# A change to a kernel

A Trainium2 kernel in raw Bass. Each change is traced through the code before it is run; then its result is given, and at the end why.

## The inputs

From the reference program:

~~~python
D_MODEL = 1024
BATCH = 1
SEQ = 512
DEPTH = 1
MEM_LEN = 256
HEAD_DIM = 64
ATTN_WIDTH = D_MODEL // 2
N_Q_HEADS = ATTN_WIDTH // HEAD_DIM
N_KV_HEADS = N_Q_HEADS // 4
Q_PER_KV = N_Q_HEADS // N_KV_HEADS
WINDOW = 128
BLOCK = 128
CONV_CH = D_MODEL // 4
CONV_WIDTH = 31
MEM_WIDTH = D_MODEL // 4
N_MEM_HEADS = MEM_WIDTH // HEAD_DIM
MIX_WIDTH = ATTN_WIDTH + CONV_CH + MEM_WIDTH
ROPE_THETA = 500000.0
ROPE_DIM = HEAD_DIM // 4
D_FF = 256 * math.ceil(8 * D_MODEL / 3 / 256)
EPS = 1e-6
Q_COLS = N_Q_HEADS * HEAD_DIM
KV_COLS = N_KV_HEADS * HEAD_DIM
GLU_COLS = 2 * CONV_CH
MQ_COLS = N_MEM_HEADS * HEAD_DIM
IN_COLS = Q_COLS + 2 * KV_COLS + GLU_COLS + MQ_COLS
SPLITS = [Q_COLS, Q_COLS + KV_COLS, Q_COLS + 2 * KV_COLS, Q_COLS + 2 * KV_COLS + GLU_COLS]
DEPTH_2 = 2
N_MIXERS = 2
N_HEADS = 16
N_KV_HEADS_2 = 4
GROUP = N_HEADS // N_KV_HEADS_2
IDX_HEADS = 8
IDX_DIM = 64
TOPK_MAX = 256
Q_BLOCK = 128
ROPE_THETA_2 = 10000.0
CONV_WIDTH_2 = 3
NORM_EPS = 1e-6
def setup_inputs(seed=0):
    out = dict(first_inputs(seed))
    for name, value in second_inputs(seed + 1).items():
        if name != "x":
            out[name + "_2"] = value
    return out
def setup_inputs(seed=0):
    import zlib
    import numpy as np
    out = dict(_drawn_inputs(seed))
    spreads = {}
    factors = {'g_q': 7.972,
     'g_k': 7.877,
     'sinks': 64.0,
     'b_dw': 3.859,
     'g_conv_ln': 2.918,
     'b_conv_ln': 8.0,
     'g_mem': 8.0,
     'g_mq': 8.0,
     'g_mk': 8.0,
     'norm1_g_2': 4.602,
     'norm2_g_2': 7.299,
     'attn_q_norm_g_2': 8.0,
     'attn_k_norm_g_2': 8.0,
     'idx_k_ln_g_2': 8.0,
     'idx_k_ln_b_2': 8.0}
    for name, (base, spread) in spreads.items():
        noise = np.random.default_rng([zlib.crc32(name.encode()), seed]).standard_normal(out[name].shape)
        drawn = base * np.exp(spread * noise) if base else spread * noise
        out[name] = __import__('jax').numpy.asarray(drawn.astype(out[name].dtype))
    for name, factor in factors.items():
        out[name] = (out[name] * factor).astype(out[name].dtype)
    return out
~~~

## The kernel

This version passes the check below. Parts that the changes do not touch are left out, as marked.

~~~python
import numpy as np
import concourse.bass as bass
from concourse import mybir
F32 = mybir.dt.float32
F32R = mybir.dt.float32r
BF16 = mybir.dt.bfloat16
I32 = mybir.dt.int32
ALU = mybir.AluOpType
ACT = mybir.ActivationFunctionType
AX = mybir.AxisListType
T = 512
NF = 22
NEG = -1.0e30
FLOOR = -3.0e38
KB = 1024
# ... lines 16 to 29 left out
class Line:
# ... lines 31 to 35 left out
    def wait(self, *marks):
# ... lines 37 to 46 left out
    def do(self, make, *marks):
        self.wait(*marks)
        self.n += 1
        self.items.append((make, self.sem, 1))
        return (self.sem, self.n)
    def go(self, make, *marks):
        self.wait(*marks)
        self.items.append((make, None, 0))
    def dma(self, slot, out, in_, *marks):
        self.wait(*marks)
# ... lines 57 to 71 left out
class Ring:
# ... lines 73 to 76 left out
    def take(self):
        i = self.n % len(self.tiles)
        self.n += 1
        return i, self.tiles[i], list(self.freed[i])
    def give(self, i, *marks):
        self.freed[i] = list(marks)
def two_blocks(nc, d, out_t, stage=99, dbg=None):
    f32r = lambda ap: ap.bitcast(F32)
    pe = Line(nc.alloc_semaphore("pe"))
    dv = Line(nc.alloc_semaphore("dv"))
    ac = Line(nc.alloc_semaphore("ac"))
    gp = Line(nc.alloc_semaphore("gp"))
# ... lines 89 to 95 left out
        at = top[0]
# ... lines 97 to 102 left out
    arena = top[0]
# ... lines 104 to 107 left out
    WH = [keep(f"wh{i}", [128, 1024], F32R) for i in range(NSPLIT)]
    WL = [keep(f"wl{i}", [128, 1024], F32R) for i in range(NSPLIT)]
    V = keep("vec", [128, NVEC], F32)
    C = keep("cst", [128, NCST], F32)
    tt = Ring([keep(f"t{i}", [128, T], F32) for i in range(4)])
# ... lines 113 to 124 left out
    SS = keep("ss", [128, 80], F32)
    RR = keep("rr", [128, 80], F32)
    small = keep("small", [128, 3, 40], F32)
    newt = keep("newt", [128, 32], F32)
# ... lines 129 to 132 left out
    ROPE1 = [keep(f"rope1_{i}", [128, 4, 16], F32) for i in range(6)]
    ROPE2 = [keep(f"rope2_{i}", [128, 4, 64], F32) for i in range(6)]
    assert top[0] <= 229344, top[0]
    def vec(name, a=0, n=1):
        s = VEC[name][0] + a
        return V[:, s:s + n]
    ident = C[:, 0:128]
    def at(name, shape, dtype, offset):
        return nc.alloc_sbuf_tensor_at("s_" + name, shape, dtype, offset=offset)
    PS = nc.alloc_psum_tensor("ps", [128, 8, 512], F32)
# ... lines 143 to 209 left out
    def prep(number):
        while len(w_ready) <= number and st["prep"] < len(stream):
# ... lines 212 to 221 left out
            else:
# ... lines 223 to 225 left out
                m1 = ac.do(lambda e, raw=raw, s=s, n=n: e.activation(WH[s][:, 0:n], raw[:, 0:n], ACT.Copy),
# ... lines 227 to 232 left out
    def take(ahead=NSPLIT - 1):
        w = st["used"]
        st["used"] += 1
        prep(w + ahead)
        marks, s = w_ready[w]
        return w, WH[s], WL[s], marks
    def mm3(out, a, b, start, stop, mark=False):
# ... lines 240 to 261 left out
    class Norm:
# ... lines 263 to 266 left out
        def add(self, m, mark, src=None):
# ... lines 268 to 272 left out
            sq = ac.do(lambda e: e.activation(t[:, :], src, ACT.Square), mark, was)
# ... lines 274 to 285 left out
        def finish(self, eps=1e-6, scale=1.0 / 1024):
            i, t, sq = self.last
# ... lines 288 to 321 left out
    def project(w, bank, xin, rhs_pair, nk=8, beside=None):
        i, wh, wl, marks = w
        pe.wait(marks, free[bank])
        for k in range(nk):
            pe.wait(xin[k])
            if beside is not None and k == 6:
                beside()
# ... lines 329 to 334 left out
    def project2(banks, xin):
        units = [take(NSPLIT - 1), take(NSPLIT - 2)]
        for (i, wh, wl, marks), bank in zip(units, banks):
            pe.wait(marks, free[bank])
        for k in range(8):
            pe.wait(xin[k])
            out = []
            for (i, wh, wl, marks), bank in zip(units, banks):
                out.append(mm3(PS[:, bank, :], (wh[:, k * 128:(k + 1) * 128], wl[:, k * 128:(k + 1) * 128]),
                               nx(k), k == 0, k == 7, mark=(k == 7)))
        for (i, wh, wl, marks), m in zip(units, out):
            w_done[i] = m
        return out
    def ffn(xin, post, rmark_fn, tail, norm, beside={}):
        rmark = None
        hm = []
        was = h_free[0]
        waiting = []
        def out_of_psum(j, gb, ub, mg, mu, rmark):
            i, t, tw = tt.take()
            if post:
                a = dv.do(lambda e: e.tensor_tensor(t[:, :], PS[:, gb, :], RB[:, :], ALU.mult), mg, rmark, tw)
                free[gb] = [a]
                a = ac.do(lambda e: e.activation(t[:, :], t[:, :], ACT.Silu), a)
            else:
                a = ac.do(lambda e: e.activation(t[:, :], PS[:, gb, :], ACT.Silu), mg, tw)
# ... lines 361 to 363 left out
            h = ac.do(lambda e: e.activation(HH[:, j, :], t[:, :], ACT.Copy), a, was)
            l = dv.do(lambda e: e.tensor_tensor(HL[:, j, :], t[:, :], f32r(HH[:, j, :]), ALU.subtract), a, h, was)
            tt.give(i, h, l)
            hm.append([h, l])
        for j in range(NF):
# ... lines 369 to 371 left out
            else:
                mg = project(take(), gb, xin, nx)
                rb = []
                if rmark_fn is not None and j == 1:
                    mark_rc = rmark_fn()
                    mu = project(take(), ub, xin, nx, beside=lambda: rb.append(to_rb(mark_rc)))
# ... lines 378 to 387 left out
            if j in beside:
                beside[j]()
        n_free[:] = [last]
        for m in range(8):
            bank = 4 + m % 2
            for a, b in ((0, 8), (8, 15), (15, 22)):
                i, wh, wl, marks = take()
                pe.wait(marks, free[bank])
# ... lines 396 to 409 left out
    def tail1(norm, gname):
        def tail(m, bank, mark):
            i, t, tw = tt.take()
            a = dv.do(lambda e: e.scalar_tensor_tensor(t[:, :], PS[:, bank, :], 0.5, RB[:, :],
                                                       ALU.mult, ALU.mult), mark, tw)
            free[bank] = [a]
            a = dv.do(lambda e: e.tensor_tensor(X[:, m, :], X[:, m, :], t[:, :], ALU.add), a, x_read[m])
            tt.give(i, a)
# ... lines 418 to 425 left out
    x_read = [[] for _ in range(8)]
# ... lines 427 to 432 left out
    def angles(p, nf, invf, C, S):
        n = 4 * nf
        i1, t1, w1 = tt.take()
        i2, t2, w2 = tt.take()
# ... lines 437 to 448 left out
        c = ac.do(lambda e: e.activation(v2, v1, ACT.Sin, scale=0.5), a)
# ... lines 450 to 453 left out
        tt.give(i1, s, c)
        tt.give(i2, c1, c2)
        return [c1, c2, s1, s]
    def with_gain(nf, C, S, g, CG, SG, mark):
        full = lambda v: v.unsqueeze(1).to_broadcast([128, 4, v.shape[1]])
        a = gp.do(lambda e: e.tensor_tensor(CG[:, :, :], C[:, :, :], full(g), ALU.mult), mark, m_v)
        b = gp.do(lambda e: e.tensor_tensor(SG[:, :, 0:nf], S[:, :, 0:nf], full(g[:, nf:2 * nf]), ALU.mult))
        c = gp.do(lambda e: e.tensor_tensor(SG[:, :, nf:2 * nf], S[:, :, nf:2 * nf], full(g[:, 0:nf]), ALU.mult))
        return [a, b, c]
    def rope(x, C, S, nf, mark, tables, q=None):
        q = q or dv
        i1, t1, w1 = tt.take()
        i2, t2, w2 = tt.take()
        n = 1
        for k in x.shape[1:]:
            n *= k
        if len(x.shape) == 4:
            form = dict(h=x.shape[2], f=x.shape[3])
            v1 = t1[:, 0:n].rearrange("p (b h f) -> p b h f", **form)
            v2 = t2[:, 0:n].rearrange("p (b h f) -> p b h f", **form)
            f = lambda t: t.unsqueeze(2).to_broadcast([128, x.shape[1], x.shape[2], t.shape[2]])
        else:
            v1 = t1[:, 0:n].rearrange("p (h f) -> p h f", f=x.shape[2])
            v2 = t2[:, 0:n].rearrange("p (h f) -> p h f", f=x.shape[2])
            f = lambda t: t.unsqueeze(1).to_broadcast([128, x.shape[1], t.shape[1]])
        lo, hi = slice(0, nf), slice(nf, 2 * nf)
        a = q.do(lambda e: e.tensor_tensor(v1, x, f(C), ALU.mult), mark, tables, w1)
        b = q.do(lambda e: e.tensor_tensor(v2[..., lo], x[..., hi], f(S[..., lo]), ALU.mult), w2)
        c = q.do(lambda e: e.tensor_tensor(v2[..., hi], x[..., lo], f(S[..., hi]), ALU.mult))
        m = q.do(lambda e: e.tensor_tensor(x, v1, v2, ALU.add), a, b, c)
# ... lines 484 to 499 stand in the diff
            i, t, w = tt.take()
            sq = ac.do(lambda e, a=a, k=k, t=t: e.activation(t[:, 0:k * 64], x[:, a * 64:(a + k) * 64], ACT.Square),
                       mark, w)
            s = dv.do(lambda e, a=a, k=k, t=t: e.tensor_reduce(
                ss[:, a:a + k], t[:, 0:k * 64].rearrange("p (h f) -> p h f", f=64), AX.X, ALU.add), sq)
# ... lines 505 to 511 stand in the diff
            m = pe.do(lambda e, src=src, col=col: e.transpose(PS[0:src.shape[1], bank, col:col + 128], src, ident))
        return m
    def two_parts(hi, lo, src, mark, was=None, scale=None, bank=None):
        if scale is None:
            a = ac.do(lambda e: e.activation(hi, src, ACT.Copy), mark, was)
            b = dv.do(lambda e: e.tensor_tensor(lo, src, f32r(hi), ALU.subtract), a, was)
        else:
            a = ac.do(lambda e: e.activation(hi, src, ACT.Copy, scale=scale), mark, was)
            b = dv.do(lambda e: e.scalar_tensor_tensor(lo, src, scale, f32r(hi), ALU.mult, ALU.subtract), a, was)
        if bank is not None:
            free[bank] = [b]
        return [a, b]
# ... lines 524 to 536 left out
    m_rope1, m_rope2 = [], []
    def tables1():
        R = ROPE1
        m = angles(0, 8, C[:, 384:392], R[0], R[1])
        m_rope1.extend([m, with_gain(8, R[0], R[1], vec("gq_r", 0, 16), R[2], R[3], m),
                        with_gain(8, R[0], R[1], vec("gk_r", 0, 16), R[4], R[5], m)])
    def tables2():
        R = ROPE2
        m = angles(1, 32, C[:, 392:424], R[0], R[1])
        m_rope2.extend([m, with_gain(32, R[0], R[1], vec("gq2", 0, 64), R[2], R[3], m),
                        with_gain(32, R[0], R[1], vec("gk2", 0, 64), R[4], R[5], m)])
    ffn(list(xin), True, nn.finish, tail1(n2, "g_mix"), n2, {3: tables1, 6: tables2})
    norm = n2
    def finish():
# ... lines 551 to 554 left out
        with nc.Block() as block:
            @block.sync
            def _(e):
                sp.emit(e)
            @block.tensor
            def _(e):
                pe.emit(e)
            @block.vector
            def _(e):
                dv.emit(e)
            @block.scalar
            def _(e):
                ac.emit(e)
            @block.gpsimd
            def _(e):
                gp.emit(e)
    if stage <= 1:
        return finish()
    def softmax_rows(P, heads, nk, read, bias, den, rd, marks, extra=None):
        pm = []
        for h in heads:
            pm.append(ac.do(lambda e, h=h: e.activation(P[:, h, nk], read(h)[0], ACT.Exp, bias=bias[:, h:h + 1],
                                                        accum_out=den[:, h:h + 1], **read(h)[1]), marks))
        return pm
    def normalise(P, heads, nk, rd, mark):
        return [gp.do(lambda e, h=h: e.tensor_scalar(P[:, h, nk], P[:, h, nk], rd[:, h:h + 1], 0.0,
                                                     ALU.mult, ALU.add), mark) for h in heads]
    def run(scores, turns, products, lag):
        scores, turns = list(scores), list(turns)
        order = []
        while len(scores) > 2 or (scores and not turns):
            order.append(scores.pop(0))
            if products and len(products) + len(turns) > lag:
                order.append(None)
            if len(order) >= 4:
                break
        while scores or turns:
            if turns:
                order.append(turns.pop(0))
            if scores:
                order.append(scores.pop(0))
        for f in order:
            if f is None:
                if products:
                    products.pop(0)()
                continue
            f()
            while len(products) > lag:
                products.pop(0)()
    kraw = at("kraw", [128, 4, 128], F32, arena + 48 * KB)
    qraw = at("qraw", [128, 4, 512], F32, arena + 40 * KB)
    mqraw = at("mqraw", [128, 4, 256], F32, arena + 50 * KB)
    mkraw = at("mkraw", [128, 2, 256], F32, arena + 54 * KB)
    memraw = at("memraw", [128, 8, 256], F32, arena)
    qTh = at("qth", [128, 4, T], F32R, arena)
    qTl = at("qtl", [128, 4, T], F32R, arena + 8 * KB)
    kTh = at("kth", [128, T], F32R, arena + 16 * KB)
    kTl = at("ktl", [128, T], F32R, arena + 18 * KB)
    mqTh = at("mqth", [128, 2, T], F32R, arena + 20 * KB)
    mqTl = at("mqtl", [128, 2, T], F32R, arena + 24 * KB)
    mkTh = at("mkth", [128, 2, 256], F32R, arena + 28 * KB)
    mkTl = at("mktl", [128, 2, 256], F32R, arena + 30 * KB)
    Vh = at("vh", [128, 4, 128], F32R, arena + 32 * KB)
    Vl = at("vl", [128, 4, 128], F32R, arena + 34 * KB)
    MVh = at("mvh", [128, 2, 256], F32R, arena + 36 * KB)
    MVl = at("mvl", [128, 2, 256], F32R, arena + 38 * KB)
    PTh = [at(f"pth{i}", [128, 512], F32R, arena + (40 + 4 * i) * KB) for i in range(4)]
    PTl = [at(f"ptl{i}", [128, 512], F32R, arena + (42 + 4 * i) * KB) for i in range(4)]
    YH = at("yh", [128, 8, T], F32R, arena + 56 * KB)
    YL = at("yl", [128, 8, T], F32R, arena + 72 * KB)
# ... lines 625 to 631 stand in the diff
    was = h_free[0]
    xin1 = list(xin)
# ... lines 634 to 640 stand in the diff
        if c == 0:
            mark_rc = norm.finish()
            rb = []
            ma = project(take(), 1, xin1, nx, beside=lambda: rb.append(to_rb(mark_rc)))
            rmark = rb[0]
        else:
            ma = project(take(), 3, xin1, nx)
        i, t, tw = tt.take()
        gb, ab = 2 * c, 2 * c + 1
        a = dv.do(lambda e, t=t, gb=gb: e.tensor_tensor(t[:, :], PS[:, gb, :], RB[:, :], ALU.mult), mg, rmark, tw)
        free[gb] = [a]
        a = ac.do(lambda e, t=t: e.activation(t[:, :], t[:, :], ACT.Sigmoid), a)
        a = dv.do(lambda e, t=t: e.tensor_tensor(t[:, :], t[:, :], RB[:, :], ALU.mult), a)
        a = dv.do(lambda e, t=t, c=c, ab=ab: e.tensor_tensor(HPAD[:, c, 30:542], PS[:, ab, :], t[:, :], ALU.mult),
                  a, ma, was)
# ... lines 656 to 702 stand in the diff
        for m in range(8):
            g = vec("g_mem", m)
            src = memraw[:, m, :]
            a = ac.do(lambda e, m=m, g=g, src=src: e.activation(memh[:, m, :], src, ACT.Copy, scale=g), m_mem, was)
            b = dv.do(lambda e, m=m, g=g, src=src: e.scalar_tensor_tensor(
                meml[:, m, :], src, g, f32r(memh[:, m, :]), ALU.mult, ALU.subtract), a, was)
            mem_m.append([a, b])
            if m == 0:
                macc[:] = [ac.do(lambda e, src=src: e.activation(ACC[:, 0:256], src, ACT.Square), acc_free)]
            else:
                i, t, tw = tt.take()
                sq = ac.do(lambda e, t=t, src=src: e.activation(t[:, 0:256], src, ACT.Square), tw)
                macc[:] = [gp.do(lambda e, t=t: e.tensor_tensor(ACC[:, 0:256], ACC[:, 0:256], t[:, 0:256], ALU.add),
                                 sq, macc)]
                tt.give(i, macc)
            yield
    memory = mem_steps()
    def bg(n, other=0, pool=0):
        for _ in range(n):
            next(conv, None)
        for _ in range(other):
# ... lines 724 to 731 stand in the diff
            kk = min(per, 8 - k)
            for q in range(kk):
                pe.wait(xmarks[k])
                w = (wh[:, q * cols:(q + 1) * cols], wl[:, q * cols:(q + 1) * cols])
                for b in range(nblk):
                    if k == 0:
                        pe.wait(free[banks[b]])
                    m = mm3(PS[:, banks[b], 0:cols], xpair(k, b), w, k == 0, k == 7,
                            mark=(b == nblk - 1 and q == kk - 1))
                k += 1
            w_done[i] = m
            if beside is not None:
                beside(u)
        return m
# ... lines 746 to 748 left out
    mk_ = token_major(4, (4, 5, 6, 7), nxb, xin1, 4, 512, 2, beside=lambda u: bg(5, 2, 1))
    km, vm, mqm = [], [], []
    for b in range(4):
        r = rc[:, b:b + 1]
        km.append(ac.do(lambda e, b=b, r=r: e.activation(kraw[:, b, :], PS[:, 4 + b, 0:128], ACT.Copy, scale=r),
                        mk_, was))
        mqm.append(ac.do(lambda e, b=b, r=r: e.activation(mqraw[:, b, :], PS[:, 4 + b, 256:512], ACT.Copy, scale=r),
                         was))
# ... lines 757 to 769 stand in the diff
        for b in range(2):
            m = pe.do(lambda e, b=b: e.matmul(PS[:, 6, b:b + 1], ACC[:, b * 128:(b + 1) * 128], ones[:, :],
                                              start=True, stop=True))
        acc_free[:] = [m]
        a = dv.do(lambda e: e.tensor_scalar(SS[:, 64:66], PS[:, 6, 0:2], 1.0 / 1024, 1e-6, ALU.mult, ALU.add), m)
# ... lines 775 to 783 stand in the diff
    for b in range(4):
        a = ac.do(lambda e, b=b: e.activation(qraw[:, b, :], PS[:, b, :], ACT.Copy, scale=rc[:, b:b + 1]), mq_, was)
        free[b] = [a]
# ... lines 787 to 828 stand in the diff
        pp.give(i, n_free)
    t_bank = Ring([4, 5])
    o_bank = Ring([6, 7])
    small_free = [[], [], []]
    m_ns = dv.do(lambda e: e.tensor_scalar(nsink[:, :], vec("sinks", 0, 8), -1.0, None, ALU.mult), m_v)
    class Step:
# ... lines 835 to 840 stand in the diff
        st_.s, st_.pi, st_.was_p = pp.take()
        st_.P = PP[st_.pi]
        st_.o = st_.s % 3
        st_.small = lambda j, n: small[:, st_.o, 8 * j:8 * j + n]
        st_.ms = {}
        return st_
    def window(n):
        st_ = new_step()
# ... lines 849 to 854 left out
        def maxima(pair):
            for i in (2 * pair, 2 * pair + 1):
                for g in range(2):
                    e_ = 2 * i + g
                    m = dv.do(lambda e, i=i, g=g, e_=e_: e.tensor_tensor_reduce(
                        P[:, e_, nk], PS[:, 2 * g + i // 2, i % 2 * 256 + c0:i % 2 * 256 + 256], C[:, 128 + c0:384],
                        rq[:, n * 8 + e_:n * 8 + e_ + 1], FLOOR, ALU.add, ALU.max, mx[:, e_:e_ + 1]),
                        st_.ms[2 * (i | 1) + g], m_rq8, m_c, st_.was_p, small_free[st_.o])
                    tops.append(m)
                    free[2 * g + i // 2] = [m]
        def rest():
            b = dv.do(lambda e: e.scalar_tensor_tensor(nm, mx, -1.0, nsink[:, :], ALU.mult, ALU.min), tops, m_ns)
            c = dv.do(lambda e: e.tensor_tensor(sk, vec("sinks", 0, 8), nm, ALU.add), b)
# ... lines 868 to 873 left out
        def score(i):
            def f():
                pe.wait(kT, qT[i])
                for g in range(2):
# ... lines 878 to 882 left out
                    st_.ms[2 * i + g] = mm3(
                        PS[:, bank, a + c0:a + 256], (qTh[rows, i, blk(n)], qTl[rows, i, blk(n)]),
                        (kTh[rows, k0:(n + 1) * 128], kTl[rows, k0:(n + 1) * 128]), True, True, mark=True)
# ... lines 886 to 890 left out
        def turn(g, c, first, last):
            def f():
                if first:
                    st_.ob = o_bank.take()[1]
                bank_t = t_bank.take()[1]
                m = transposes(bank_t, [(P[:, 2 * i + g, c * 128:(c + 1) * 128], i * 128) for i in range(4)], st_.pm)
                if g == 1 and last:
                    pp.give(st_.pi, m)
                    p_last.append(m)
                k, kk, pw = pt.take()
                parts = two_parts(PTh[kk][:, :], PTl[kk][:, :], PS[:, bank_t, :], m, pw, bank=bank_t)
                ob = st_.ob
                def product():
                    pe.wait(parts, vm)
                    if first:
                        pe.wait(free[ob])
                    kb = n - 1 + c
                    m = mm3(PS[:, ob, :], (Vh[:, kb, :], Vl[:, kb, :]), (PTh[kk][:, :], PTl[kk][:, :]),
                            first, last, mark=True)
                    pt.give(k, m)
                    if last:
                        rows = slice(64 * g, 64 * g + 64)
                        src = PS[rows, ob, :].rearrange("p (i t) -> p i t", i=4)
                        ym[n].append(two_parts(YH[rows, 0:4, blk(n)], YL[rows, 0:4, blk(n)], src, m, mem_used,
                                               bank=ob))
                products.append(product)
            return f
        chunks = (1,) if n == 0 else (0, 1)
        st_.scores = [score(i) for i in range(4)]
        st_.turns = [turn(g, c, c == chunks[0], c == chunks[-1]) for g in range(2) for c in chunks]
        return st_
    def memory_step(n):
        st_ = new_step()
        P = st_.P
        mx, nm, den, rd = (st_.small(j, 4) for j in range(4))
        r = rmq[:, n * 4:n * 4 + 4]
        nk = slice(0, 256)
        def rest():
# ... lines 929 to 933 left out
            a = dv.do(lambda e: e.scalar_tensor_tensor(pair(nm), pair(mx), -1.0, rgp, ALU.mult, ALU.mult), a, m_rmq8)
            pm = []
            for h in range(4):
                j = h % 2 * 2 + h // 2
                pm.append(ac.do(lambda e, h=h, j=j: e.activation(
                    P[:, h, :], PS[:, b0 + j // 2, j % 2 * 256:j % 2 * 256 + 256], ACT.Exp, bias=nm[:, j:j + 1],
                    scale=r[:, h:h + 1], accum_out=den[:, h:h + 1]), a, st_.was_p))
# ... lines 941 to 944 left out
        def score(p):
            def f():
                if p == 0:
                    st_.b0 = 2 * (s_bank.take()[1])
                pe.wait(mqT[p], mkT[0])
                for g in range(2):
# ... lines 951 to 954 left out
                    st_.ms[2 * p + g] = mm3(
                        PS[:, bank, p * 256:p * 256 + 256], (mqTh[rows, p, blk(n)], mqTl[rows, p, blk(n)]),
                        (mkTh[rows, p, :], mkTl[rows, p, :]), True, True, mark=True)
# ... lines 958 to 960 left out
        def turn(c):
            def f():
# ... lines 963 to 965 left out
                bank_t = t_bank.take()[1]
                m = transposes(bank_t, [(P[:, h, blk(c)], h * 128) for h in range(4)], st_.pm)
                if c == 1:
                    pp.give(st_.pi, m)
                    p_last.append(m)
                k, kk, pw = pt.take()
                parts = two_parts(PTh[kk][:, :], PTl[kk][:, :], PS[:, bank_t, :], m, pw, bank=bank_t)
# ... lines 973 to 976 left out
                def product():
                    pe.wait(mvm, free[ob])
                    for p in range(2):
                        for c in range(2):
                            k, kk, parts = pts[c]
                            pe.wait(parts)
                            m = mm3(PS[:, ob, p * 256:p * 256 + 256], (MVh[:, c, blk(p)], MVl[:, c, blk(p)]),
                                    (PTh[kk][:, p * 256:p * 256 + 256], PTl[kk][:, p * 256:p * 256 + 256]),
                                    c == 0, c == 1, mark=True)
                    for k, kk, parts in pts:
                        pt.give(k, m)
                    for g in range(2):
                        rows = slice(64 * g, 64 * g + 64)
                        src = PS[rows, ob, :].rearrange("p (a t) -> p a t", a=2)[:, :, g * 128:g * 128 + 128]
                        ym[4 + n].append(two_parts(YH[rows, 6:8, blk(n)], YL[rows, 6:8, blk(n)], src, m,
                                                   [mem_used, conv_all, conv_m], bank=ob))
                products.append(product)
            return f
        st_.scores = [score(0), score(1)]
        st_.turns = [turn(0), turn(1)]
        return st_
    def conv_norm_mean():
        pe.wait(conv_m, m_onesq, free[2])
        for c in range(2):
            m = pe.do(lambda e, c=c: e.matmul(PS[:, 2, :], onesq[:, :], CACC[:, c, :], start=c == 0, stop=c == 1))
        sq = []
        for c in range(2):
            a = dv.do(lambda e, c=c: e.tensor_tensor(CACC[:, c, :], CACC[:, c, :], PS[:, 2, :], ALU.subtract), m)
            conv_m[c] = a
            i, t, tw = tt.take()
            b = ac.do(lambda e, c=c, t=t: e.activation(t[:, :], CACC[:, c, :], ACT.Square), a, tw)
            sq.append((i, t, b))
        free[2] = [a]
        return sq
    def conv_norm_var(sq):
        pe.wait(free[2])
        for b in range(4):
            for c in range(2):
                i, t, mk = sq[c]
                m = pe.do(lambda e, b=b, c=c, t=t: e.matmul(PS[:, 2, b:b + 1], t[:, b * 128:(b + 1) * 128],
                                                            onesq[:, 0:1], start=c == 0, stop=c == 1), mk)
        for i, t, mk in sq:
            tt.give(i, m)
        a = dv.do(lambda e: e.tensor_scalar(rv[:, :], PS[:, 2, 0:4], 1e-6, None, ALU.add), m)
        free[2] = [a]
        return gp.do(lambda e: e.tensor_tensor(rc[:, :], rv[:, :], half[:, 0:4], ALU.pow), a, rc_free)
    def conv_out(mark):
        pe.wait(mark, m_c, free[3])
        for b in range(4):
            m = pe.do(lambda e, b=b: e.transpose(PS[:, 3, b * 128:(b + 1) * 128],
                                                 rc[:, b:b + 1].to_broadcast([128, 128]), ident))
        rc_free[:] = [m]
        for c in range(2):
            i, t, tw = tt.take()
            a = dv.do(lambda e, c=c, t=t: e.tensor_tensor(t[:, :], CACC[:, c, :], PS[:, 3, :], ALU.mult),
                      m, conv_m[c], tw)
            b = ac.do(lambda e, c=c, t=t: e.activation(t[:, :], t[:, :], ACT.Silu, scale=vec("g_ln", c),
                                                       bias=vec("b_ln", c)), a)
            y = two_parts(YH[:, 4 + c, :], YL[:, 4 + c, :], t[:, :], b, [a, mem_used, conv_all])
            ym_conv.append(y)
            tt.give(i, *y)
        free[3] = [a]
    ym_conv = []
# ... lines 1040 to 1081 stand in the diff
    if dbg:
        ends = [sp.dma(slot("dbg"), dbg["yh"], f32r(YH[:, :, :]), ym, ym_conv)]
        sp.wait(ends)
    norm = Norm()
    korder = (0, 1, 2, 3, 6, 7, 4, 5)
    ymarks = {k: [ym[n] for n in range(4)] for k in range(4)}
    ymarks.update({k: [ym[4 + n] for n in range(4)] for k in (6, 7)})
    ymarks.update({k: ym_conv for k in (4, 5)})
    def out_projection(A, B, marks, korder, tail, norm):
        for m_ in range(8):
# ... lines 1092 to 1094 left out
            for n, k in enumerate(korder):
                if m_ == 7 and n == 7:
                    norm.early()
                pe.wait(marks[k])
# ... lines 1099 to 1126 left out
    for l in range(2):
        for k, g in ((1, "n1g"), (4, "n2g")):
            s_ = MOD[:, l * 48 + k * 8:l * 48 + k * 8 + 8]
            m_mod.append(dv.do(lambda e, s_=s_, g=g, l=l: e.scalar_tensor_tensor(
                s_, s_, 1.0, vec(g, l * 8, 8), ALU.add, ALU.mult), m_b))
# ... lines 1132 to 1134 left out
    def modulated(norm, l, half_):
# ... lines 1136 to 1138 left out
        def low(m, i, t, n, h):
            lo = dv.do(lambda e: e.tensor_tensor(NL[:, m, :], t[:, :], f32r(NH[:, m, :]), ALU.subtract),
                       n, h, n_free)
            xin[m] = [h, lo]
            tt.give(i, h, lo)
        for m in range(8):
            i, t, tw = tt.take()
            a = dv.do(lambda e, m=m, t=t: e.tensor_tensor(t[:, :], X[:, m, :], PS[:, 7, :], ALU.mult),
                      m_r, x_m[m], tw)
            A, B = mod(l, 3 * half_ + 1, m), mod(l, 3 * half_, m)
            h = ac.do(lambda e, m=m, t=t, A=A, B=B: e.activation(NH[:, m, :], t[:, :], ACT.Identity,
                                                                 bias=B, scale=A), a, m_mod, n_free)
            n = gp.do(lambda e, t=t, A=A, B=B: e.tensor_scalar(t[:, :], t[:, :], A, B, ALU.mult, ALU.add), a, h, m_mod)
# ... lines 1152 to 1170 left out
    q2h = at("q2h", [128, 8, T], F32R, arena)
    q2l = at("q2l", [128, 8, T], F32R, arena + 16 * KB)
    k2h = at("k2h", [128, 2, T], F32R, arena + 32 * KB)
    k2l = at("k2l", [128, 2, T], F32R, arena + 36 * KB)
# ... lines 1175 to 1182 left out
    qih = at("qih", [128, 4, T], F32R, arena)
    qil = at("qil", [128, 4, T], F32R, arena + 8 * KB)
# ... lines 1185 to 1188 left out
    kih = at("kih", [128, T], F32R, cact_at)
    kil = at("kil", [128, T], F32R, cact_at + 2 * KB)
    OH, OL = NH, NL
    lo_on["e"] = gp
    was = h_free[0]
    R = ROPE2
    bm = lambda t, b: t[:, b, :]
    m_qi = token_major(4, (0, 1, 2, 3), nxb, xin, 4, 512, 2)
    qim = []
    for b in range(4):
        a = ac.do(lambda e, b=b: e.activation(qiraw[:, b, :], PS[:, b, :], ACT.Copy), m_qi, was)
        free[b] = [a]
        qim.append(rope(qiraw[:, b, :].rearrange("p (h f) -> p h f", f=64), R[0][:, b, :], R[1][:, b, :], 32,
                        a, m_rope2))
    m_kk = token_major(3, (4, 5, 6, 7), nxb, xin, 4, 328, 3)
    k2m, kim, wim = [], [], []
    for b in range(4):
        kim.append(ac.do(lambda e, b=b: e.activation(kiraw[:, b, 0:64], PS[:, 4 + b, 256:320], ACT.Copy), m_kk, was))
        wim.append(ac.do(lambda e, b=b: e.activation(wiraw[:, b, :], PS[:, 4 + b, 320:328], ACT.Copy,
                                                     scale=float(8 ** -0.5 * 64 ** -0.5)), was))
        k2m.append(ac.do(lambda e, b=b: e.activation(k2raw[:, b, :], PS[:, 4 + b, 0:256], ACT.Copy), was))
        free[4 + b] = [k2m[-1]]
    ki = kiraw[:, :, 0:64]
    s4 = SS[:, 72:76]
    r4 = RR[:, 72:76]
    full4 = lambda v: v.unsqueeze(2).to_broadcast([128, 4, 64])
    over4 = lambda v: v.unsqueeze(1).to_broadcast([128, 4, 64])
    i, t, tw = tt.take()
# ... lines 1217 to 1220 left out
    a = dv.do(lambda e: e.tensor_tensor(tv, ki, ki, ALU.mult), c, tw)
    a = dv.do(lambda e: e.tensor_reduce(s4, tv, AX.X, ALU.add), a)
    tt.give(i, a)
    a = dv.do(lambda e: e.tensor_scalar(s4, s4, 1.0 / 64, 1e-6, ALU.mult, ALU.add), a)
    a = gp.do(lambda e: e.tensor_tensor(r4, s4, half[:, 0:4], ALU.pow), a, m_half)
    a = dv.do(lambda e: e.tensor_tensor(ki, ki, full4(r4), ALU.mult), a, c)
    a = dv.do(lambda e: e.tensor_tensor(ki, ki, over4(vec("ig", 0, 64)), ALU.mult), a, m_v)
    a = dv.do(lambda e: e.tensor_tensor(ki, ki, over4(vec("ib", 0, 64)), ALU.add), a)
    a = rope(kiraw[:, :, 0:64].unsqueeze(2), R[0][:, :, :], R[1][:, :, :], 32, a, m_rope2)
    m_ki = dv.do(lambda e: e.tensor_copy(kiraw[:, :, 64:128], kiraw[:, :, 0:64]), a)
    rk2 = SS[:, 0:16]
    m_rk2 = head_rms(k2raw[:, :, :].rearrange("p b n -> p (b n)"), SS[:, 0:16], RR[:, 0:16], 16, k2m)
    k16 = k2raw[:, :, :].rearrange("p b (h f) -> p (b h) f", f=64)
    m_k2 = []
    for a_ in range(0, 16, 8):
        a = dv.do(lambda e, a_=a_: e.tensor_tensor(
            k16[:, a_:a_ + 8, :], k16[:, a_:a_ + 8, :],
            RR[:, a_:a_ + 8].unsqueeze(2).to_broadcast([128, 8, 64]), ALU.mult), m_rk2, k2m)
        b_ = a_ // 4
        v4 = k2raw[:, b_:b_ + 2, :].rearrange("p b (h f) -> p b h f", f=64)
        m_k2.append(rope(v4, R[4][:, b_:b_ + 2, :], R[5][:, b_:b_ + 2, :], 32, a, m_rope2))
    m_vv = token_major(2, (0, 1, 2, 3), nxb, xin, 4, 256, 4)
# ... lines 1243 to 1249 left out
        bank = (5, 6, 7, 4)[c]
# ... lines 1251 to 1254 left out
        bank = 5 + p
# ... lines 1256 to 1262 left out
    for b in (1, 2, 3):
        nk = (b + 1) * 128
        o = off[b]
        for h in range(8):
# ... lines 1267 to 1272 left out
            i, t, tw = tt.take()
# ... lines 1274 to 1277 left out
            if h == 0:
                m1 = dv.do(lambda e, t=t, w=w, o=o, nk=nk: e.tensor_scalar(
# ... lines 1280 to 1311 left out
    def bg(n):
        for _ in range(n):
            next(top, None)
    q2m = []
    m_rq2 = []
    for hf in range(2):
        banks = (0, 1, 2, 3) if hf == 0 else (4, 5, 6, 7)
# ... lines 1319 to 1326 left out
        m_rq2.append(dv.do(lambda e, hf=hf: e.tensor_scalar(q2r[:, hf, :], q2r[:, hf, :], 0.125, None, ALU.mult), mr))
# ... lines 1328 to 1335 left out
        bank = 4 + c % 4
        m = transposes(bank, [(q2raw[:, c // 4, b, blk(c % 4)], b * 128) for b in range(4)], q2m[4 * (c // 4):4 * (c // 4) + 4])
        qT2.append(two_parts(q2h[:, c, :], q2l[:, c, :], PS[:, bank, :], m, [was, i_last], bank=bank))
    pt = Ring([0, 1, 2, 3])
# ... lines 1340 to 1382 left out
    def values2(b, g, st_):
# ... lines 1384 to 1386 left out
        ob, bank_o, _ = o_bank.take()
        for c in range(b + 1):
            tb, bank_t, _ = t_bank.take()
# ... lines 1390 to 1429 left out
    was = h_free[0]
# ... lines 1431 to 1433 left out
    for c in range(8):
# ... lines 1435 to 1439 left out
        i, t, tw = tt.take()
# ... lines 1441 to 1568 left out
~~~

## The check

Each version is built for the chip and then run in the instruction-level simulator with its race detector on. The run must end, and the outputs must be finite and agree with the reference within bounds. A version can fail by a data race, a semaphore race, a deadlock, NaN or inf, wrong values, a read of memory that it has not written, or a refusal by the build. The simulator fills memory that was never written with NaN and refuses most reads of bytes that still belong to an earlier tile. The race detector takes semaphore waits and drains, with what follows from them, as order. Queue order serves between TensorE's matmuls and transposes, except in the row-tile case below; on another engine it does not order a compute instruction's write after an earlier compute instruction's read, whatever the distance. It also counts as data races, when nothing orders them, two engines on one PSUM bank and 32-partition quadrant, reads included; two matmuls from different row tiles of one tiling mode into one bank and quadrant; and two Pool instructions in which different Q7 cores both read or both write the same 16 partitions, the cores being counted from each operand's start partition. A wait on an engine's compute instruction covers its earlier compute instructions. Most reads of SBUF or PSUM bytes last written under another tensor's name are refused, padding included.

## Change 1, to the kernel above

~~~diff
--- before.py
+++ after.py
@@ -484,16 +484,19 @@
         tt.give(i1, m)
         tt.give(i2, m)
         return m
-    def rsqrt(y, x, t, *marks):
+    def rsqrt(y, x, t, *marks, between=lambda: None):
         yi, xi = y.bitcast(I32), x.bitcast(I32)
         a = dv.do(lambda e: e.tensor_scalar(yi, xi, 1, None, ALU.logical_shift_right), *marks)
         a = dv.do(lambda e: e.tensor_scalar(yi, yi, -1.0, float(0x5F3759DF), ALU.mult, ALU.add), a)
         for _ in range(3):
+            between()
             a = dv.do(lambda e: e.tensor_tensor(t, y, y, ALU.mult), a)
+            between()
             a = dv.do(lambda e: e.scalar_tensor_tensor(t, t, -0.5, x, ALU.mult, ALU.mult), a)
+            between()
             a = dv.do(lambda e: e.scalar_tensor_tensor(y, t, 1.5, y, ALU.add, ALU.mult), a)
         return a
-    def head_rms(x, ss, r, n, mark):
+    def head_rms(x, ss, r, n, mark, between=lambda: None):
         done = []
         for a in range(0, n, 8):
             k = min(8, n - a)
@@ -505,7 +508,7 @@
             tt.give(i, s)
             done.append(s)
         m = dv.do(lambda e: e.tensor_scalar(ss[:, 0:n], ss[:, 0:n], 1.0 / 64, 1e-6, ALU.mult, ALU.add), done)
-        return rsqrt(r[:, 0:n], ss[:, 0:n], newt[:, 0:n], m)
+        return rsqrt(r[:, 0:n], ss[:, 0:n], newt[:, 0:n], m, between=between)
     def transposes(bank, parts, *marks):
         pe.wait(list(marks), m_c, free[bank])
         for src, col in parts:
@@ -625,7 +628,7 @@
     memh = at("memh", [128, 8, 256], F32R, arena + 56 * KB)
     meml = at("meml", [128, 8, 256], F32R, arena + 72 * KB)
     CACC = at("cacc", [128, 2, T], F32, arena + 64 * KB)
-    CACC2 = at("cacc2", [128, 2, T], F32, arena + 68 * KB)
+    CACC2 = at("cacc2", [128, T], F32, arena + 68 * KB)
     HPAD = at("hpad", [128, 2, 544], F32, arena + 80 * KB)
     PP = [at(f"pp{i}", [128, 8, 256], F32, n_at + 8 * i * KB) for i in range(3)]
     lo_on["e"] = gp
@@ -634,7 +637,45 @@
     blk = lambda b: slice(b * 128, (b + 1) * 128)
     m_mem = sp.dma(slot("mem"), memraw[:, :, :], d["mem"], was)
     pad = dv.do(lambda e: e.memset(HPAD[:, :, 0:30], 0.0), was)
+    NDVE = 19
+    conv_m = [None, None]
+    conv_g = [None]
     hp = []
+    taps = [(j, 0) for j in range(8)]
+    for j in range(23):
+        taps += [(8 + j, 0)] + [(j, 1)] * (j < NDVE)
+    first = [True, True]
+    def conv_steps():
+        for j, c in taps:
+            w = vec("w_dw", c * 31 + j)
+            if j == 0:
+                conv_m[c] = dv.do(lambda e, c=c, w=w: e.tensor_scalar(
+                    CACC[:, c, :], HPAD[:, c, 0:512], w, vec("b_dw", c), ALU.mult, ALU.add), hp[c], pad, was)
+            else:
+                conv_m[c] = dv.do(lambda e, c=c, w=w, j=j: e.scalar_tensor_tensor(
+                    CACC[:, c, :], HPAD[:, c, j:j + 512], w, CACC[:, c, :], ALU.mult, ALU.add), conv_m[c])
+            yield
+        for _ in conv2:
+            pass
+        conv_m[1] = dv.do(lambda e: e.tensor_tensor(CACC[:, 1, :], CACC[:, 1, :], CACC2[:, :], ALU.add),
+                          conv_m[1], conv_g[0])
+        yield
+    def conv_steps2():
+        for j in range(NDVE, 31):
+            w = vec("w_dw", 31 + j)
+            if j == NDVE:
+                conv_g[0] = ac.do(lambda e, w=w, j=j: e.activation(
+                    CACC2[:, :], HPAD[:, 1, j:j + 512], ACT.Copy, scale=w), hp[1], pad, was)
+            else:
+                i, t, tw = tt.take()
+                a = ac.do(lambda e, w=w, j=j, t=t: e.activation(
+                    t[:, :], HPAD[:, 1, j:j + 512], ACT.Copy, scale=w), hp[1], pad, tw)
+                conv_g[0] = gp.do(lambda e, t=t: e.tensor_tensor(CACC2[:, :], CACC2[:, :], t[:, :], ALU.add),
+                                  conv_g[0], a)
+                tt.give(i, conv_g[0])
+            yield
+    conv = conv_steps()
+    conv2 = conv_steps2()
     rmark = None
     for c in range(2):
         mg = project(take(), 2 * c, xin1, nx)
@@ -656,47 +697,10 @@
         free[ab] = [a]
         tt.give(i, a)
         hp.append(a)
+        if c == 0:
+            for _ in range(7):
+                next(conv)
     rb_free[:] = [a]
-    NDVE = 21
-    conv_m = [None, None]
-    conv_g = [None, None]
-    def conv_steps():
-        for j in range(NDVE):
-            for c in range(2):
-                w = vec("w_dw", c * 31 + j)
-                if j == 0:
-                    conv_m[c] = dv.do(lambda e, c=c, w=w: e.tensor_scalar(
-                        CACC[:, c, :], HPAD[:, c, 0:512], w, vec("b_dw", c), ALU.mult, ALU.add), hp[c], pad, was)
-                else:
-                    conv_m[c] = dv.do(lambda e, c=c, w=w, j=j: e.scalar_tensor_tensor(
-                        CACC[:, c, :], HPAD[:, c, j:j + 512], w, CACC[:, c, :], ALU.mult, ALU.add), conv_m[c])
-                yield
-        for c in range(2):
-            while len(conv_g_done) < 2:
-                next(conv2)
-            conv_m[c] = dv.do(lambda e, c=c: e.tensor_tensor(CACC[:, c, :], CACC[:, c, :], CACC2[:, c, :], ALU.add),
-                              conv_m[c], conv_g[c])
-            yield
-    conv_g_done = []
-    def conv_steps2():
-        for j in range(NDVE, 31):
-            for c in range(2):
-                w = vec("w_dw", c * 31 + j)
-                if j == NDVE:
-                    conv_g[c] = ac.do(lambda e, c=c, w=w, j=j: e.activation(
-                        CACC2[:, c, :], HPAD[:, c, j:j + 512], ACT.Copy, scale=w), hp[c], pad, was)
-                else:
-                    i, t, tw = tt.take()
-                    a = ac.do(lambda e, c=c, w=w, j=j, t=t: e.activation(
-                        t[:, :], HPAD[:, c, j:j + 512], ACT.Copy, scale=w), hp[c], pad, tw)
-                    conv_g[c] = gp.do(lambda e, c=c, t=t: e.tensor_tensor(
-                        CACC2[:, c, :], CACC2[:, c, :], t[:, :], ALU.add), conv_g[c], a)
-                    tt.give(i, conv_g[c])
-                if j == 30:
-                    conv_g_done.append(c)
-                yield
-    conv = conv_steps()
-    conv2 = conv_steps2()
     mem_m = []
     macc = []
     def mem_steps():
@@ -724,8 +728,7 @@
             next(memory, None)
         for _ in range(pool):
             next(conv2, None)
-    def token_major(groups, banks, xpair, xmarks, nblk, cols, per, beside=None):
-        k = 0
+    def token_major(groups, banks, xpair, xmarks, nblk, cols, per, beside=None, k=0):
         for u in range(groups):
             i, wh, wl, marks = take()
             pe.wait(marks)
@@ -757,13 +760,12 @@
         vm.append(two_parts(Vh[:, b, :], Vl[:, b, :], PS[:, 4 + b, 128:256], mk_, was, scale=r, bank=4 + b))
     rq, rk = RR[:, 0:32], RR[:, 32:40]
     rmq, rmk = RR[:, 40:56], RR[:, 56:64]
-    m_rk = head_rms(kraw[:, :, :].rearrange("p b n -> p (b n)"), SS[:, 32:40], rk, 8, km)
-    m_rmq = head_rms(mqraw[:, :, :].rearrange("p b n -> p (b n)"), SS[:, 40:56], rmq, 16, mqm)
+    fill = lambda: bg(1)
+    m_rk = head_rms(kraw[:, :, :].rearrange("p b n -> p (b n)"), SS[:, 32:40], rk, 8, km, between=fill)
     k8 = kraw[:, :, :].rearrange("p b (h f) -> p (b h) f", f=64)
     a = dv.do(lambda e: e.tensor_tensor(k8, k8, rk.unsqueeze(2).to_broadcast([128, 8, 64]), ALU.mult), m_rk, km)
     k4 = kraw[:, :, :].rearrange("p b (h f) -> p b h f", f=64)[:, :, :, 0:16]
     m_k = rope(k4, ROPE1[4][:, :, :], ROPE1[5][:, :, :], 8, a, m_rope1)
-    m_rmq8 = dv.do(lambda e: e.tensor_scalar(rmq, rmq, 0.125, None, ALU.mult), m_rmq)
     m_rmem = []
     def mem_norm():
         pe.wait(macc, m_ones, free[6])
@@ -775,9 +777,15 @@
         free[6] = [a]
         m_rmem[:] = [gp.do(lambda e: e.tensor_tensor(RR[:, 64:66], SS[:, 64:66], half[:, 0:2], ALU.pow), a, m_half)]
     def beside_q(u):
-        bg(5, 0, 1)
+        if u == 0:
+            mem_norm()
+            bg(1, 0, 2)
         if u == 1:
-            mem_norm()
+            m_rmq = head_rms(mqraw[:, :, :].rearrange("p b n -> p (b n)"), SS[:, 40:56], rmq, 16, mqm, between=fill)
+            m_rmq8.append(dv.do(lambda e: e.tensor_scalar(rmq, rmq, 0.125, None, ALU.mult), m_rmq))
+        if u > 1:
+            bg(6, 0, 3)
+    m_rmq8 = []
     mq_ = token_major(4, (0, 1, 2, 3), nxb, xin1, 4, 512, 2, beside=beside_q)
     n_free[:] = [mq_]
     qm = []
@@ -787,42 +795,44 @@
         qm.append(a)
     rc_free[:] = [vm, qm]
     q4 = qraw[:, :, :].rearrange("p b (h f) -> p b h f", f=64)[:, :, :, 0:16]
-    m_rq = head_rms(qraw[:, :, :].rearrange("p b n -> p (b n)"), SS[:, 0:32], rq, 32, qm)
-    m_q = rope(q4, ROPE1[2][:, :, :], ROPE1[3][:, :, :], 8, [qm, m_rq], m_rope1)
-    m_rq8 = dv.do(lambda e: e.tensor_scalar(rq, rq, 0.125, None, ALU.mult), m_rq)
     def memb(k, b):
         s = slice(b * 128, (b + 1) * 128)
         return memh[:, k, s], meml[:, k, s]
-    mm_ = token_major(4, (4, 5), memb, mem_m, 2, 512, 2)
-    mem_used = [mm_]
-    m = transposes(7, [(kraw[:, b, :], b * 128) for b in range(4)], m_k)
-    kT = two_parts(kTh[:, :], kTl[:, :], PS[:, 7, :], m, was, scale=vec("gk_n"), bank=7)
+    m_q = rope(q4, ROPE1[2][:, :, :], ROPE1[3][:, :, :], 8, qm, m_rope1)
+    token_major(2, (6, 7), memb, mem_m, 2, 512, 2)
+    m_rq = head_rms(qraw[:, :, :].rearrange("p b n -> p (b n)"), SS[:, 0:32], rq, 32, qm, between=fill)
+    m_rq8 = dv.do(lambda e: e.tensor_scalar(rq, rq, 0.125, None, ALU.mult), m_rq)
+    m = transposes(4, [(kraw[:, b, :], b * 128) for b in range(4)], m_k)
+    kT = two_parts(kTh[:, :], kTl[:, :], PS[:, 4, :], m, was, scale=vec("gk_n"), bank=4)
     qT = []
     qwas = [was, mem_m]
     for c in range(4):
-        bank = (0, 1, 2, 3)[c]
-        m = transposes(bank, [(qraw[:, b, blk(c)], b * 128) for b in range(4)], m_q)
-        qT.append(two_parts(qTh[:, c, :], qTl[:, c, :], PS[:, bank, :], m, qwas, scale=vec("gq_n"), bank=bank))
+        m = transposes(c, [(qraw[:, b, blk(c)], b * 128) for b in range(4)], m_q)
+        qT.append(two_parts(qTh[:, c, :], qTl[:, c, :], PS[:, c, :], m, qwas, scale=vec("gq_n"), bank=c))
     raw_done = [m]
-    mkm, mvm = [], []
-    for b in range(2):
-        r = RR[:, 64 + b:65 + b]
-        mkm.append(ac.do(lambda e, b=b, r=r: e.activation(mkraw[:, b, :], PS[:, 4 + b, 0:256], ACT.Copy, scale=r),
-                         mm_, m_rmem, was))
-        mvm.append(two_parts(MVh[:, b, :], MVl[:, b, :], PS[:, 4 + b, 256:512], mm_, was, scale=r, bank=4 + b))
-    m_rmk = head_rms(mkraw[:, :, :].rearrange("p b n -> p (b n)"), SS[:, 56:64], rmk, 8, mkm)
     mqT, mkT = [], []
     def mq_turn(p):
-        m = transposes(6 + p, [(mqraw[:, b, blk(p)], b * 128) for b in range(4)], mqm)
-        mqT.append(two_parts(mqTh[:, p, :], mqTl[:, p, :], PS[:, 6 + p, :], m, was, scale=vec("gmq"), bank=6 + p))
+        m = transposes(4 + p, [(mqraw[:, b, blk(p)], b * 128) for b in range(4)], mqm)
+        mqT.append(two_parts(mqTh[:, p, :], mqTl[:, p, :], PS[:, 4 + p, :], m, was, scale=vec("gmq"), bank=4 + p))
         raw_done.append(m)
+    mkm, mvm = [], []
+    m_mk = []
+    def mkv_out():
+        for b in range(2):
+            r = RR[:, 64 + b:65 + b]
+            mkm.append(ac.do(lambda e, b=b, r=r: e.activation(mkraw[:, b, :], PS[:, 6 + b, 0:256], ACT.Copy, scale=r),
+                             mm_, m_rmem, was))
+            mvm.append(two_parts(MVh[:, b, :], MVl[:, b, :], PS[:, 6 + b, 256:512], mm_, was, scale=r, bank=6 + b))
+    def mk_norm():
+        m_rmk = head_rms(mkraw[:, :, :].rearrange("p b n -> p (b n)"), SS[:, 56:64], rmk, 8, mkm)
+        m_mk.append(dv.do(lambda e: e.tensor_tensor(mk8, mk8, rmk.unsqueeze(2).to_broadcast([128, 8, 64]),
+                                                    ALU.mult), m_rmk))
     def mk_turn():
-        m = transposes(6, [(mkraw[:, b, blk(p)], p * 256 + b * 128) for p in range(2) for b in range(2)], m_mk)
-        mkT.append(two_parts(mkTh[:, :, :], mkTl[:, :, :], PS[:, 6, :].rearrange("p (a n) -> p a n", a=2), m, was,
-                             scale=vec("gmk"), bank=6))
-        raw_done.append(m)
-        for i in range(4):
-            pt.give(i, *raw_done)
+        bank = t_bank.take()[1]
+        m = transposes(bank, [(mkraw[:, b, blk(p)], p * 256 + b * 128) for p in range(2) for b in range(2)], m_mk)
+        mkT.append(two_parts(mkTh[:, :, :], mkTl[:, :, :], PS[:, bank, :].rearrange("p (a n) -> p a n", a=2), m,
+                             was, scale=vec("gmk"), bank=bank))
+        pt.give(3, m)
     pt = Ring([0, 1, 2, 3])
     pp = Ring([0, 1, 2])
     for i in range(3):
@@ -835,6 +845,7 @@
         pass
     ym = [[] for _ in range(8)]
     p_last = []
+    mem_used = []
     s_bank = Ring([0, 1])
     def new_step():
         st_ = Step()
@@ -1040,42 +1051,38 @@
     products = []
     conv_all = []
     mk8 = mkraw[:, :, :].rearrange("p b (h f) -> p (b h) f", f=64)
+    token_major(1, (6, 7), memb, mem_m, 2, 512, 2, k=4)
     mq_turn(0)
     mq_turn(1)
-    m_mk = dv.do(lambda e: e.tensor_tensor(mk8, mk8, rmk.unsqueeze(2).to_broadcast([128, 8, 64]), ALU.mult), m_rmk)
-    steps = []
-    def advance(st_, lag, extra=None):
-        steps.append(st_)
-        turns = steps[-3].turns if len(steps) > 2 else []
-        if extra:
-            turns = [extra] + turns
-        run(st_.scores if st_ else [], turns, products, lag)
-    DEPTH_ = 2
+    for i in range(4):
+        pt.give(i, *raw_done)
     s0 = window(0)
-    run(s0.scores, [mk_turn], products, 1)
-    bg(0, 0, 3)
+    run(s0.scores, [], products, 1)
+    mm_ = token_major(1, (6, 7), memb, mem_m, 2, 512, 2, k=6)
+    mem_used.append(mm_)
+    mkv_out()
     s1 = window(1)
     run(s1.scores, [], products, 1)
     s2 = window(2)
-    bg(0, 0, 3)
     run(s2.scores, s0.turns, products, 2)
-    bg(4, 0, 3)
+    mk_norm()
+    mk_turn()
     s3 = window(3)
     run(s3.scores, s1.turns, products, 2)
-    bg(4, 0, 3)
     m0 = memory_step(0)
     run(m0.scores, s2.turns, products, 2)
-    bg(62)
+    m1 = memory_step(1)
+    run(m1.scores, s3.turns, products, 2)
+    bg(80)
     conv_all.extend(conv_m)
-    sq = conv_norm_mean()
-    m1 = memory_step(1)
     s_bank.n = 0
-    run(m1.scores, s3.turns, products, 2)
-    mark = conv_norm_var(sq)
     m2 = memory_step(2)
     run(m2.scores, m0.turns, products, 1)
+    sq = conv_norm_mean()
+    s_bank.n = 0
     m3 = memory_step(3)
     run(m3.scores, m1.turns, products, 1)
+    mark = conv_norm_var(sq)
     run([], m2.turns, products, 1)
     run([], m3.turns, products, 0)
     conv_out(mark)
~~~

### Trace

1. Hunks in order.
- `rsqrt` and `head_rms` gain a `between` callback, called before each of nine Newton instructions; they touch `newt`, `SS` and `RR`.
- `CACC2` shrinks to [128, T], at arena+68 KB to +70 KB.
- The conv generators move ahead of the projection loop. `NDVE` becomes 19, with a new `taps` order. Only channel 1 uses `CACC2`.
- Seven taps are issued at `c == 0`, and the old generators are removed.
- `token_major` takes a starting `k`.
- The `head_rms` of `mqraw` moves into `beside_q(1)`, and `mem_norm` (bank 6) into `beside_q(0)`.
- `rope` of `q4` now precedes the `head_rms` of `qraw` and waits on `qm` instead of `[qm, m_rq]`.
- The memory projection moves to banks 6 and 7, split 2+1+1. The k transpose uses bank 4, and the mq transposes use banks 4 and 5.
- `mkv_out`, `mk_norm` and `mk_turn` are separated, `mem_used` becomes a list, and the step schedule is rewritten.

2. Does interleaving break `rsqrt`? Each Newton instruction waits on `a`, the mark of its predecessor, and an inserted tap touches only `CACC`, `HPAD` and the constants it reads in `V`. `newt` is shared by successive calls, but the first write of `t` in a later call waits on a newer `dv` mark, which covers the earlier reads. `bg` is called with no `tt` tile held, since `tt.give(i, s)` comes before `rsqrt`. Nothing fails here.

3. Are the taps complete? Channel 0 gets 0..7 and then 8..30, which is 31. Channel 1 gets 0..18 on `dv`, and `conv_steps2` gives 19..30, twelve more. The list has 8+23+19 = 50 entries plus the closing add, so 51 calls. The seven early calls use (0..6, 0) and need only `hp[0]`, which exists by then. The first read of `hp[1]` is tap (0, 1), after the loop. The write of `HPAD[:, 1, 30:542]` is disjoint from channel 0's reads.

4. When does the conv end? 7 + 20 in the k/v `token_major` + 9 in the k norm + 1 at u=0 + 9 at u=1 = 46. At u=2, four calls reach 50, and the fifth drains `conv2` and adds `CACC2` while waiting on `conv_g[0]`. Later calls use `next(conv, None)` and do nothing. `conv_m` is therefore final well before `conv_all.extend(conv_m)`.

5. Is `macc` complete when `mem_norm` runs at u=0? `bg(5, 2, 1)` over four units makes eight memory steps, so all eight squares have been added. Bank 6 is guarded by `free[6]` from the v evacuation, and the running q accumulation is in banks 0..3.

6. Next, the moved q norm. The old order was `m_rq = head_rms(...)`, then `rope(..., [qm, m_rq], ...)`. Now comes `m_q = rope(q4, ROPE1[2][:, :, :], ROPE1[3][:, :, :], 8, qm, m_rope1)`, then `token_major(2, ...)`, then `m_rq = head_rms(qraw..., 32, qm, between=fill)`. The final `rope` instruction is `dv`, `tensor_tensor(x, v1, v2, ALU.add)`, writing the first 16 columns of every 64-wide head of `qraw` in place. The first `head_rms` instruction is on `ac`: `activation(t[:, 0:k * 64], x[:, a * 64:(a + k) * 64], ACT.Square)` with marks `mark, w`. For a=0, k=8 it reads columns 0..511, block 0 of `qraw`, which includes the roped columns.

7. What orders that read after the write? `mark` is `qm`, four `ac` marks older than the rope. `w` is the freed list of the `tt` tile taken. `rope` takes two of the four tiles, say A and B, and gives both with its mark `m`. The printed code between takes no further tile, so `head_rms` takes C for a=0 and D for a=8, and A and B only for a=16 and a=24. C and D were last given before the rope. Only the last two chunks obtain the rope's mark through the ring; chunks 0 and 1 do not.

8. Could an intervening `ac` wait carry the order? `token_major(2, ...)` makes PE wait on weight marks, `mem_m`, `free[6]` and `free[7]`, all independent of the rope. Weight preparation puts activations on `ac`, and the low halves go to Pool through `lo_on["e"] = gp`. Part of `prep`'s wait list is left out, but every printed dependency of it is on weights and older work. No printed line makes `ac` wait for `m_q` before the square. The old `m_rq` mark ordered square before rope, and its removal leaves neither direction ordered. The Trainium skill's architecture page states that the engines run in parallel and synchronise only through semaphores. This is an SBUF data race between ScalarE's read and VectorE's write.

9. What if the timing happened to fall one way? `ROPE1[2]` and `ROPE1[3]` come from `with_gain(..., vec("gq_r", 0, 16), ...)`, so the roped columns carry the gain `g_q`, scaled by 7.972. For k, `rk` is computed and multiplied in before its rope. An rms of `qraw` after the rope includes the gain in a quarter of the columns and gives a different `rq`. That is a second fault, a wrong value, seen only at the final comparison.

10. Is the split memory accumulation intact? The k values are 0..3, 4..5 and 6..7; `start` is at k=0 and `stop` at k=7. The weights are taken in stream order, since no other `take()` comes between. While banks 6 and 7 are open, the other writes go to 4 (kT), 0..3 (qT), 4 and 5 (mq) and 0..3 (`s0` scores). The first `o_bank` product comes after `mkv_out` resets `free[6]` and `free[7]`. This holds.

11. Are the overlays safe? `YH[..., 0:4]` lies on `memh` and `YL[..., 0:4]` on `meml`. Products begin after `mem_used.append(mm_)`, and the list is read at product time. `mkraw` lies at +54 KB on `PTl[3]`. `mk_turn` ends with `pt.give(3, m)` before any turn that takes index 3: `s0` has one chunk for each of two g, so it takes indices 0 and 1. The `s1` turns come after `mk_turn`. Closed by that line.

12. Deadlock? Each printed wait names a mark recorded earlier in program order, so the trace order itself is a valid execution. `mkT[0]` and `mqT` exist before `memory_step(0)` scores, and `m_rmq8` is filled at u=1.

13. Weighing: the unordered `Square` of `qraw` against the in-place rope depends on marks, not on luck, and is met during the run. The gain inside the norm would show only in the outputs. The forecast is that the race detector stops this version at `qraw`.

Verdict before the run: it fails with a data race (chance of passing: 4 in 100).

### Result

The version failed with a data race.

~~~text
RaceCondition: Single-core race (core 0)
WRITE(s_qraw_102) without proper synchronization with prior op READ(s_qraw_102) which is Activation instruction #219, but this WRITE is only synchronized with Activation instructions through #216.
Prior Instruction I-16328 : ACT Activation wait:S[gp]>=55 out=[dt.float32@s_t3_69_set:[[512, 128], [1, 512]]] in=[dt.float32@s_qraw_102_set:[[2048, 128], [1, 512]], 0, 1, 0] func=ActivationFunctionType.Square  update:S[ac]++1
Current Instruction I-12770 : DVE TensorTensor wait:S[dv]>=352 out=[dt.float32@s_qraw_102_set:[[2048, 128], [64, 32], [1, 16]]] in=[dt.float32@s_t1_67_set:[[512, 128], [1, 512]], dt.float32@s_t2_68_set:[[512, 128], [1, 512]]] op=AluOpType.add  update:S[dv]++1
~~~

## Trying a fix

Steps 6 to 8 found it: READ `I-16328`, Activation #219, is the first chunk's `Square` of `s_qraw_102`; WRITE `I-12770` is the final add of `rope`, synchronised through Activation #216 only. The repair must restore norm before rope; a wait for `m_q` alone would leave the wrong rms of step 9.

~~~diff
--- before.py
+++ after.py
@@ -799,7 +799,7 @@
         s = slice(b * 128, (b + 1) * 128)
         return memh[:, k, s], meml[:, k, s]
-    m_q = rope(q4, ROPE1[2][:, :, :], ROPE1[3][:, :, :], 8, qm, m_rope1)
     token_major(2, (6, 7), memb, mem_m, 2, 512, 2)
     m_rq = head_rms(qraw[:, :, :].rearrange("p b n -> p (b n)"), SS[:, 0:32], rq, 32, qm, between=fill)
+    m_q = rope(q4, ROPE1[2][:, :, :], ROPE1[3][:, :, :], 8, [qm, m_rq], m_rope1)
     m_rq8 = dv.do(lambda e: e.tensor_scalar(rq, rq, 0.125, None, ALU.mult), m_rq)
     m = transposes(4, [(kraw[:, b, :], b * 128) for b in range(4)], m_k)
~~~

`m_rq` follows every reduction, and each reduction follows its `Square`, so the in-place add now comes after all four reads and `rq` is taken before the gain. The q transposes still wait for `m_q`, and `raw_done` then also covers the squares before `PTh` reuses the bytes. No tile or wait cycle is added. The remaining risk is a fault in the rewritten memory or conv schedule that this race hid, since parts of those steps are left out. Chance of passing: 85 in 100.

The patched version passed the check.

The run confirms that norm before rope, with rope waiting for `m_rq`, clears the race and gives outputs within bounds; the patched version was not run on a chip. The patch cures the fault. It gives up the change's placing of the q rope ahead of the q norm and of `token_major(2, ...)`, and rope also waits for the Newton instructions, where the squares would have been enough. The norms of `kraw` and `mkraw` already precede their in-place updates.

## Why change 1 failed

The Trainium skill's architecture page decides the case: engines are ordered only through semaphores. Before the change, `[qm, m_rq]` on `rope` protected the reads, because `m_rq` descends from all four squares. Its place after `head_rms` also kept the gain out of the norm. On a chip ScalarE may read raw or rotated columns in the first two chunks, and the last two read gained ones; those effects were not run.

The trace in hindsight. The forecast was right, and steps 6 to 8 decided it. The message bears out the ring argument of step 7, since the square's tile is not one of rope's two. Step 8 leaned partly on the left-out lines of `prep`; the message settles that doubt for the reported read.

Step 9 names the second fault rightly, but its opening question makes it seem to hang on timing. By step 7's own count, a=16 and a=24 wait for rope, so blocks 2 and 3 take the gained columns on every schedule; only blocks 0 and 1 depend on timing.

Step 1 is wrong in a small point: `mem_used` was already a list, `[mm_]`; it now starts empty and is filled later. The recounts hold: 50 taps, 51 calls, 46 before u=2, `PTl[3]` at +54 KB. The patched version keeps the conv, bank and overlay changes, and they passed together under the check.

To carry over. When an in-place update and a reduction that reads the same buffer change places, first settle whether the reduction is meant to see the values before or after the update. Then check that the one that must come second waits for the other, directly or through other marks.
